# A change to a kernel

A Trainium2 kernel in Tile for eight cores. Each change is traced through the code before it is run; then its result is given, and at the end why.

## The inputs

From the reference program:

~~~python
D_MODEL = 1024
BATCH = 1
SEQ = 512
DEPTH = 1
HEAD_DIM = 64
MIX_WIDTH = D_MODEL
GROUP_WIDTH = MIX_WIDTH // 4
CONV_WIDTH = 3
POOL_WINDOWS = (2, 4, 8, 16)
POOL_GROUP = GROUP_WIDTH // len(POOL_WINDOWS)
DSA_HEADS = GROUP_WIDTH // HEAD_DIM
IDX_HEADS = 8
IDX_DIM = 64
DSA_TOPK_MAX = 256
MOBA_HEADS = GROUP_WIDTH // HEAD_DIM
MOBA_BLOCK = 256
MOBA_TOPB_MAX = 3
REL_BUCKETS = 32
REL_MAX_DIST = 128
N_ATTN_HEADS = DSA_HEADS + MOBA_HEADS
D_FF = -(-8 * D_MODEL // (3 * 256)) * 256
PLE_DIM = 256
Q_BLOCK = 128
MOBA_Q_BLOCK = 64
RMS_EPS = 1e-6
SPLIT_SIZES = (GROUP_WIDTH, GROUP_WIDTH, GROUP_WIDTH,
               GROUP_WIDTH,
               GROUP_WIDTH, GROUP_WIDTH, GROUP_WIDTH, IDX_HEADS * IDX_DIM, IDX_DIM, IDX_HEADS,
               GROUP_WIDTH, GROUP_WIDTH, GROUP_WIDTH)
IN_COLS = sum(SPLIT_SIZES)
kernel_name = "hybrid_conv_pool_dsa_moba_trunk"
_drawn_inputs = setup_float32
def setup_float32(seed: int = 0) -> dict:
    key = jax.random.key(0)
    ks = jax.random.split(key, 20)
    f32 = jnp.float32
    def nrm(k, shape, scale):
        return jax.random.normal(k, shape, f32) * scale
    def gain(k, shape):
        return 1.0 + 0.05 * jax.random.normal(k, shape, f32)
    return {
        "x": nrm(ks[0], (BATCH, SEQ, D_MODEL), 1.0),
        "p": nrm(ks[1], (DEPTH, BATCH, SEQ, PLE_DIM), 1.0),
        "rel_bias": nrm(ks[2], (N_ATTN_HEADS, REL_BUCKETS), 0.5),
        "g_mix_pre": gain(ks[3], (DEPTH, D_MODEL)),
        "w_in": nrm(ks[4], (DEPTH, D_MODEL, IN_COLS), D_MODEL ** -0.5),
        "conv_w": nrm(ks[5], (DEPTH, CONV_WIDTH, GROUP_WIDTH), CONV_WIDTH ** -0.5),
        "pool_w": nrm(ks[6], (DEPTH, len(POOL_WINDOWS), POOL_GROUP, POOL_GROUP), POOL_GROUP ** -0.5),
        "pool_scale": gain(ks[7], (DEPTH, GROUP_WIDTH)),
        "w_out": nrm(ks[8], (DEPTH, MIX_WIDTH, D_MODEL), MIX_WIDTH ** -0.5),
        "g_mix_post": gain(ks[9], (DEPTH, D_MODEL)),
        "g_ffn_pre": gain(ks[10], (DEPTH, D_MODEL)),
        "w_gate_up": nrm(ks[11], (DEPTH, D_MODEL, 2 * D_FF), D_MODEL ** -0.5),
        "w_down": nrm(ks[12], (DEPTH, D_FF, D_MODEL), D_FF ** -0.5),
        "g_ffn_post": gain(ks[13], (DEPTH, D_MODEL)),
        "g_ple": gain(ks[14], (DEPTH, D_MODEL)),
        "w_ple_gate": nrm(ks[15], (DEPTH, D_MODEL, D_MODEL), D_MODEL ** -0.5),
        "w_ple_proj": nrm(ks[16], (DEPTH, PLE_DIM, D_MODEL), PLE_DIM ** -0.5),
    }
def setup_float32(seed=0):
    import zlib
    import numpy as np
    out = dict(_drawn_inputs(seed))
    spreads = {}
    factors = {'g_ple': 23.858}
    for name, (base, spread) in spreads.items():
        noise = np.random.default_rng([zlib.crc32(name.encode()), seed]).standard_normal(out[name].shape)
        drawn = base * np.exp(spread * noise) if base else spread * noise
        out[name] = __import__('jax').numpy.asarray(drawn.astype(out[name].dtype))
    for name, factor in factors.items():
        out[name] = (out[name] * factor).astype(out[name].dtype)
    return out
def setup_inputs():
    return {k: jnp.asarray(v).astype(jnp.bfloat16) for k, v in setup_float32(0).items()}
~~~

## The kernel

This version passes the check below. Lines that stand in the diff are not repeated here, as marked.

~~~python
import math
import ml_dtypes
import numpy as np
import concourse.bass as bass
from concourse import mybir
F32 = mybir.dt.float32
BF = mybir.dt.bfloat16
I32 = mybir.dt.int32
ALU = mybir.AluOpType
AF = mybir.ActivationFunctionType
AX = mybir.AxisListType.X
GRP = [list(range(8))]
NEG = -1.0e30
EPS = 1e-6
def input_shard_spec():
    return {}
def _bucket(n):
    n = np.maximum(n, 0)
    nf = np.maximum(n, 1).astype(np.float32)
    large = 16 + (np.log(nf / np.float32(16)) / np.float32(math.log(8.0)) * np.float32(16)).astype(np.int32)
    return np.where(n < 16, n, np.minimum(large, 31))
def _consts():
    bf = ml_dtypes.bfloat16
    c = {}
    i = np.arange(1024)
    d = 511 - i
    oh = np.zeros((33, 1024), np.float32)
    oh[_bucket(d), i] = 1.0
# ... lines 29 to 43 stand in the diff
        for k in range(8):
            t = 64 * k + np.arange(64)
            cm[k, 64 * h:64 * h + 64] = np.where(s[None] <= t[:, None], 1e-30, NEG)
    c["cm"] = cm.reshape(1024, 256).astype(bf)
    ic = np.zeros((8, 128, 2, 64), np.float32)
    for k in range(8):
        t = 64 * k + np.arange(64)
        for g, w in enumerate((2, 4, 8, 16)):
            ic[k, (g % 2) * 64:(g % 2) * 64 + 64, g // 2] = 1.0 / np.minimum(t + 1, w)
    c["ic"] = ic.reshape(1024, 128)
    return c
def kernel(tc, ins, outs):
    nc = tc.nc
    with (
        tc.sbuf_pool(name="sb", bufs=1) as P,
        tc.sbuf_pool(name="wk", bufs=2) as W,
        tc.psum_pool(name="ps", bufs=1) as PS,
        tc.tile_pool(name="dr", bufs=1, space=bass.MemoryType.DRAM) as DR,
        tc.manual_schedule(),
    ):
        _body(tc, nc, ins, outs[0], P, W, PS, DR)
def _body(tc, nc, ins, out, P, W, PS, DR):
    consts = {k: nc.inline_tensor(v, name="k_" + k) for k, v in _consts().items()}
    V, S, G, T = nc.vector, nc.scalar, nc.gpsimd, nc.tensor
    x, w_in = ins["x"][0], ins["w_in"][0]
    def bank(i, name, dt=F32):
        return PS.tile([128, 512 if dt == F32 else 1024], dt, name=name, tag=f"b{i}")
    def sb(name, shape, dt=BF):
        return P.tile(shape, dt, name=name)
    def after(dma, inst):
# ... lines 74 to 242 stand in the diff
        rl = sb(f"rl{m}", [128, 512])
        if m % 2:
            V.tensor_scalar(out=rl[:], in0=pl[:], scalar1=0.0, scalar2=None, op0=ALU.max)
        else:
            S.activation(out=rl[:], in_=pl[:], func=AF.Relu)
        rls.append(rl)
    for m in range(4):
        for h in range(2):
            T.matmul(psc[64 * h:64 * h + 64, 0:256], lhsT=D[:, m, :], rhs=rls[m][:, 256 * h:256 * h + 256],
                     start=False, stop=m == 3, skip_group_check=True)
# ... lines 253 to 265 stand in the diff
    pown = sb("pown", [64, 256])
    nc.sync.dma_start(out=pown[:], in_=ins["p"][0, 0, bass.ds(pid * 64, 64), :])
    hb = sb("hb", [128, 4, 512])
    bap = bvd[:]
    for h in range(2):
        nc.sync.dma_start(out=hb[64 * h:64 * h + 64],
                          in_=bass.AP(bap.tensor, bap.offset + h * 1024 + 448 - pid * 64,
                                      [[1, 64], [2048, 4], [1, 512]]))
    wo = sb("wo", [128, 8, 1024])
    wod = ins["w_out"][0].rearrange("(k p) f -> p k f", p=128)
    pw = sb("pw", [128, 2, 64])
    for h in range(2):
        G.dma_start(out=pw[64 * h:64 * h + 64], in_=ins["pool_w"][0].rearrange("(j g) c d -> g c j d", g=2)[h])
    wrk = sb("wrk", [128, 256], F32)
    def topk(rounds):
        for r in rounds:
            cur = sc if r == 0 else wrk
            V.max(out=ext[:, 1 + 8 * r:9 + 8 * r], in_=cur[:])
            if r < 15:
                V.match_replace(out=wrk[:], in_to_replace=ext[:, 1 + 8 * r:9 + 8 * r], in_values=cur[:],
                                imm_value=-3.0e38)
    kall = sb("kall", [64, 8, 512])
    qall = sb("qall", [64, 8, 64])
# ... lines 289 to 316 stand in the diff
        cc.wait_inc(cc.sems[3], 16, acquire=[zr[:]])
    for q in range(4):
        d = nc.sync.dma_start(out=wo[:, 2 * q:2 * q + 2], in_=wod[:, 2 * q:2 * q + 2])
        if q == 0:
            after(d, zev)
    wgu = sb("wgu", [128, 2, 8, 352])
    gud = ins["w_gate_up"][0].rearrange("(k p) f -> p k f", p=128)
    for q in range(2):
        for h in range(2):
            nc.sync.dma_start(out=wgu[:, h, 4 * q:4 * q + 4],
                              in_=gud[:, 4 * q:4 * q + 4, bass.ds(pid * 352 + 2816 * h, 352)])
    wdn = sb("wdn", [128, 3, 1024])
# ... lines 329 to 335 stand in the diff
    S.copy(out=gv[:], in_=pvc[:, 0:40])
    def gB(n, a=0, b=8):
        return gv[:, 8 * n + a:8 * n + b].unsqueeze(2).to_broadcast([128, b - a, 64])
    yT = sb("yT", [128, 8, 64])
    def logits(i, p, last):
        a = bank(i, "att")
        T.matmul(a[:], lhsT=J2, rhs=hb[:, p, :], start=True, stop=False, skip_group_check=True)
        for h in range(2):
            T.matmul(a[64 * h:64 * h + 64, :], lhsT=qall[:, 2 * p + h, :], rhs=kall[:, 2 * p + h, :],
                     start=False, stop=last, skip_group_check=True)
        return a
    st = {}
    def soft1(p, a):
        mx = W.tile([128, 1], F32, name="mx")
        V.tensor_reduce(out=mx[:], in_=a[:], axis=AX, op=ALU.max, negate=True)
        pr = W.tile([128, 512], BF, name="pr")
        sm = W.tile([128, 1], F32, name="sm")
        S.activation(out=pr[:], in_=a[:], func=AF.Exp, bias=mx[:], accum_out=sm[:])
        st[p] = pr, sm
    def soft2(p):
        rc = W.tile([128, 1], F32, name="rc")
        V.reciprocal(out=rc[:], in_=st[p][1][:])
# ... lines 358 to 392 stand in the diff
    G.tensor_tensor(out=s4[:, :, 3:80], in0=s2[:, :, 3:80], in1=s2[:, :, 1:78], op=ALU.add)
    s8 = sb("s8", [128, 80], F32)
# ... lines 395 to 407 stand in the diff
        G.tensor_tensor(out=pd[sl, g // 2, :], in0=s[sl, 16:80], in1=ic[sl, g // 2, :], op=ALU.mult)
    pdb = sb("pdb", [128, 2, 64])
    G.tensor_tensor(out=pdb[:], in0=pd[:], in1=zr[:, 6:8, 16:80], op=ALU.subtract)
# ... lines 411 to 417 stand in the diff
            T.matmul(pp[sl, 64 * j:64 * j + 64], lhsT=pw[sl, j, :], rhs=pdb[sl, j, :], start=True, stop=True)
# ... lines 419 to 429 stand in the diff
            T.matmul(pmx[:, 64 * m:64 * m + 64], lhsT=wo[:, kt, 128 * m:128 * m + 128], rhs=yT[:, kt, :],
                     start=start and m == 0, stop=stop, skip_group_check=True)
    for n, kt in enumerate((6, 7, 2, 3, 0, 1)):
        wout(kt, n == 0, False)
    V.tensor_copy(out=bext[0:64, 1:129], in_=ext[64:128, 1:129])
    V.tensor_copy(out=bext[64:128, 1:129], in_=ext[0:64, 1:129])
    mn = sb("mn", [128, 129], F32)
    bx = bext[:]
    V.tensor_tensor(out=mn[:], in0=ext[:], in1=bass.AP(bx.tensor, bx.offset + 128, [list(bx.ap[0]), [-1, 129]]),
                    op=ALU.min)
    thr = sb("thr", [128, 1], F32)
# ... lines 441 to 456 stand in the diff
        S.activation(out=sq[:], in_=src, func=AF.Square)
        pn = bank(i, "pn")
        for m in range(8):
            T.matmul(pn[:, 0:64], lhsT=ones[:], rhs=sq[:, m, :], start=m == 0, stop=m == 7)
        ln = W.tile([128, 64], F32, name="ln")
        S.activation(out=ln[:], in_=pn[:, 0:64], func=AF.Ln, scale=1.0 / 1024, bias=eps[:])
# ... lines 463 to 490 stand in the diff
    for i, (a, b) in enumerate(CH):
        for m in range(3):
            for h in range(2):
                for k in range(a, b):
# ... lines 495 to 509 stand in the diff
    wpg = sb("wpg", [128, 8, 1024])
    pgd = ins["w_ple_gate"][0].rearrange("(k p) f -> p k f", p=128)
    for q in range(4):
        nc.sync.dma_start(out=wpg[:, 2 * q:2 * q + 2], in_=pgd[:, 2 * q:2 * q + 2])
    S.preload_act_table_set("natural_log_exp_and_others")
    MC = ((0, 3), (3, 6), (6, 8))
    fp = [sb(f"fp{c}", [128, 8, b - a, 64]) for c, (a, b) in enumerate(MC)]
    fr = [sb(f"fr{c}", [128, 8, b - a, 64]) for c, (a, b) in enumerate(MC)]
    pfs = bank(6, "pfs")
    with tc.collective(replica_groups=GRP, shared_outs=[f[:] for f in fr], sems=3) as cc:
        pf = {}
        def down(m, kts):
            if m not in pf:
                pf[m] = bank((7, 0, 1, 2, 3, 7, 0, 1)[m], "pf")
            for kt in kts:
                n = NM[kt]
                T.matmul(pf[m][:], lhsT=wdn[0:n, kt, 128 * m:128 * m + 128], rhs=hid[0:n, kt, :], start=kt == 0,
                         stop=kt == 2)
        def fev(m):
            c = [i for i, (a, b) in enumerate(MC) if a <= m < b][0]
            o = fp[c][:, :, m - MC[c][0], :]
            src = pf[m][:].rearrange("p (s f) -> p s f", s=8)
            if m % 2:
                V.tensor_copy(out=o, in_=src)
            else:
                S.copy(out=o, in_=src)
            if m + 1 == MC[c][1]:
                cc.remote_dma_broadcast_einops(fr[c][:], fp[c][:], remote_sem=cc.sems[c],
                                               rearrange="R p S m f -> S p R m f")
        for m in range(5):
            down(m, (0, 1))
        for m in range(5):
            down(m, (2,))
            fev(m)
        for m in range(5, 8):
            down(m, (0, 1, 2))
            fev(m)
        ppo = bank(4, "ppo", BF)
        for k in range(2):
            T.transpose(ppo[:, 64 * k:64 * k + 64], pown[:, 128 * k:128 * k + 128], ident[0:64, 0:64])
        poT = sb("poT", [128, 2, 64])
        S.copy(out=poT[:].rearrange("p k f -> p (k f)"), in_=ppo[:, 0:128])
        ppw = bank(5, "ppw")
        for k in range(2):
            for h in range(2):
                T.matmul(ppw[64 * h:64 * h + 64, :], lhsT=poT[:, k, :], rhs=wpp[:, k, 512 * h:512 * h + 512],
                         start=k == 0, stop=k == 1, skip_group_check=True)
        pwh = sb("pwh", [128, 512])
        S.mul(out=pwh[:], in_=ppw[:], mul=0.5)
        for c, (a, b) in enumerate(MC):
            cc.wait_inc(cc.sems[c], 16, acquire=[fr[c][:]])
# ... lines 561 to 578 stand in the diff
        for c in range(2):
            sl = slice(256 * c, 256 * c + 256)
            pgl = bank(c, "pgl")
            for k in range(8):
                for h in range(2):
# ... lines 584 to 591 stand in the diff
            cc.remote_dma_broadcast_einops(fall[c][:], fin[c][:], remote_sem=cc.sems[c], repeat="R p f -> S p R f")
        for c in range(2):
            cc.wait_inc(cc.sems[c], 16, acquire=[fall[c][:]])
    od = out[0].rearrange("(r p) (h c f) -> c h p r f", p=64, h=2, c=2)
    for c in range(2):
        nc.sync.dma_start(out=od[c, 0], in_=fall[c][0:64])
        nc.scalar.dma_start(out=od[c, 1], in_=fall[c][64:128])
~~~

## The check

Each version is built for the chip and then run in the instruction-level simulator with its race detector on. The run must end, and the outputs must be finite and agree with the reference within bounds. A version can fail by a data race, a semaphore race, a deadlock, NaN or inf, wrong values, a read of memory that it has not written, or a refusal by the build. The simulator fills memory that was never written with NaN and refuses most reads of bytes that still belong to an earlier tile. Tile gives a tile its slot at its first write; tiles of one tag take their slots in the order in which the code first writes them, while other ready work may be reordered; a deadlock over slots is found when the kernel is built. The race detector takes semaphore waits and drains, with what follows from them, as order. Queue order serves between TensorE's matmuls and transposes, except in the row-tile case below; on another engine it does not order a compute instruction's write after an earlier compute instruction's read, whatever the distance. It also counts as data races, when nothing orders them, two engines on one PSUM bank and 32-partition quadrant, reads included; two matmuls from different row tiles of one tiling mode into one bank and quadrant; and two Pool instructions in which different Q7 cores both read or both write the same 16 partitions, the cores being counted from each operand's start partition. A wait on an engine's compute instruction covers its earlier compute instructions. Most reads of SBUF or PSUM bytes last written under another tensor's name are refused, padding included.

## Change 1, to the kernel above

~~~diff
--- before.py
+++ after.py
@@ -29,15 +29,12 @@
     oh[:, d < 0] = 0.0
     oh[32, d < 0] = NEG
     c["oh"] = oh.astype(bf)
-    eye = np.eye(128, dtype=np.float32)
     e64 = np.eye(64, dtype=np.float32)
     z = np.zeros((64, 64), np.float32)
     j64 = e64[::-1]
     j2 = np.block([[j64, z], [z, j64]])
-    e0 = np.block([[e64, e64], [z, z]])
-    e1 = np.block([[z, z], [e64, e64]])
-    st = np.concatenate([e64, e64], 0)
-    c["mats"] = np.concatenate([eye, j2, e0, e1, st], 1).astype(bf)
+    ee = np.block([[e64, e64], [e64, e64]])
+    c["mats"] = np.concatenate([j2, ee], 1).astype(bf)
     cm = np.zeros((8, 128, 256), np.float32)
     for h in range(2):
         s = 256 * h + np.arange(256)
@@ -74,169 +71,139 @@
         tc.add_manual_dep(dma.ins, inst.ins.name,
                           mybir.DependencyInfo(mybir.DependencyClass.Sync, mybir.DependencyReason.DATA),
                           reason="hold the load back")
-    mats = sb("mats", [128, 576])
-    S.dma_start(out=mats[:], in_=consts["mats"][:, :])
-    ident, J2, E0, E1, st2 = (mats[:, 0:128], mats[:, 128:256], mats[:, 256:384], mats[:, 384:512], mats[:, 512:576])
     gpr = sb("gpr", [8, 128])
     S.dma_start(out=gpr[:], in_=ins["g_mix_pre"][0].rearrange("(k p) -> k p", p=128))
+    S.preload_act_table_set("natural_log_exp_and_others")
     wkd = w_in.rearrange("(k p) f -> p k f", p=128)
-    wik = sb("wik", [128, 8, 72])
-    S.dma_start(out=wik[:], in_=wkd[:, :, 2304:2376])
-    S.preload_act_table_set("natural_log_exp_and_others")
     xa = sb("xa", [128, 4, 1024])
     for j in range(4):
         nc.sync.dma_start(out=xa[:, j, :], in_=x[128 * j:128 * j + 128, :])
+    wik = sb("wik", [128, 8, 72])
+    nc.sync.dma_start(out=wik[:], in_=wkd[:, :, 2304:2376])
+    wiq = sb("wiq", [128, 8, 512])
+    for q in range(4):
+        nc.sync.dma_start(out=wiq[:, 2 * q:2 * q + 2], in_=wkd[:, 2 * q:2 * q + 2, 1792:2304])
     pid = nc.sync.partition_id()
-    xo = sb("xo", [64, 1024])
-    nc.sync.dma_start(out=xo[:], in_=x[bass.ds(pid * 64, 64), :])
-    wiq = sb("wiq", [128, 8, 512])
+    tpid = T.partition_id()
+    own = bass.ds(tpid * 64, 64)
     cm = sb("cm", [128, 256])
     nc.sync.dma_start(out=cm[:], in_=consts["cm"][bass.ds(pid * 128, 128), :])
-    for q in range(2):
-        nc.sync.dma_start(out=wiq[:, 4 * q:4 * q + 4], in_=wkd[:, 4 * q:4 * q + 4, 1792:2304])
     ones = sb("ones", [128, 128])
     G.memset(ones[:], 1.0)
-    zwin = sb("zwin", [128, 8, 80])
-    G.memset(zwin[:, 0, 0:16], 0.0)
-    eps = sb("eps", [128, 1], F32)
-    G.memset(eps[:], EPS)
+    idt = sb("idt", [128, 128])
+    G.affine_select(out=idt[:], in_=ones[:], pattern=[[-1, 128]], compare_op=ALU.is_equal, fill=0.0, base=0,
+                    channel_multiplier=1)
+    ident = idt[:]
+    onesf = sb("onesf", [128, 128], F32)
+    G.memset(onesf[:], 32.0)
     nhalf = sb("nhalf", [128, 1], F32)
     G.memset(nhalf[:], -0.5)
     qs = sb("qs", [128, 1], F32)
     G.memset(qs[:], 1.0)
     G.memset(qs[0:64], 0.125)
+    zwin = sb("zwin", [128, 8, 80])
+    G.memset(zwin[:, 0, 0:16], 0.0)
+    eps = sb("eps", [128, 1], F32)
+    G.memset(eps[:], EPS)
     ext = sb("ext", [128, 129], F32)
     G.memset(ext[:, 0:1], 3.0e38)
     bext = sb("bext", [128, 129], F32)
     G.memset(bext[:, 0:1], 3.0e38)
     relT = sb("relT", [33, 8])
     G.memset(relT[32:33, :], 1.0)
-    relb = sb("relb", [8, 32])
-    G.dma_start(out=relb[:], in_=ins["rel_bias"][:, :])
-    oh = sb("oh", [33, 1024])
-    G.dma_start(out=oh[:], in_=consts["oh"][:, :])
     code = sb("code", [128, 256], I32)
     for h in range(2):
         G.iota(code[64 * h:64 * h + 64, :], pattern=[[-1, 256]], base=511 - 256 * h, channel_multiplier=0)
-    vecs = sb("vecs", [40, 128])
-    for n, g in enumerate(("g_mix_post", "g_ffn_pre", "g_ffn_post", "g_ple")):
-        G.dma_start(out=vecs[8 * n:8 * n + 8], in_=ins[g][0].rearrange("(k p) -> k p", p=128))
-    G.dma_start(out=vecs[32:34], in_=ins["pool_scale"][0].rearrange("(k p) -> k p", p=128))
-    G.dma_start(out=vecs[34:40], in_=ins["conv_w"][0].rearrange("w (k p) -> (w k) p", p=128))
-    warm = bank(7, "warm")
-    for i in range(20):
-        T.matmul(warm[:, 0:128], lhsT=ones[:], rhs=ones[:], start=True, stop=True)
+    def warm(i, n):
+        w = bank(i, "warm")
+        for _ in range(n):
+            T.matmul(w[:, 0:128], lhsT=ones[:], rhs=ones[:], start=True, stop=True)
+    warm(7, 16)
     pg = bank(4, "pg", BF)
     T.transpose(pg[:, 0:8], gpr[:], ident[0:8, 0:8])
     gp = sb("gp", [128, 8], F32)
     V.tensor_copy(out=gp[:], in_=pg[:, 0:8])
-    gp32 = sb("gp32", [128, 8], F32)
-    V.tensor_scalar(out=gp32[:], in0=gp[:], scalar1=32.0, scalar2=None, op0=ALU.mult)
     ss = sb("ss", [128, 4], F32)
     rs = sb("rs", [128, 4], F32)
+    rsx = sb("rsx", [128, 4], F32)
     junk = sb("junk", [128, 1024])
-    junk2 = sb("junk2", [128, 1024])
     xg = sb("xg", [128, 8, 512])
     pik = bank(5, "pik")
-    ik = sb("ik", [128, 512])
-    def sumsq(j):
-        if j % 2:
-            V.scalar_tensor_tensor(out=junk2[:], in0=xa[:, j, :], scalar=1.0, in1=xa[:, j, :], op0=ALU.mult,
-                                   op1=ALU.mult, accum_out=ss[:, j:j + 1])
-        else:
-            S.activation(out=junk[:], in_=xa[:, j, :], func=AF.Square, accum_out=ss[:, j:j + 1])
+    prs = bank(6, "prs")
+    px = []
+    for j in range(4):
+        b = bank(j, f"px{j}", BF)
+        for k in range(8):
+            T.transpose(b[:, 128 * k:128 * k + 128], xa[:, j, 128 * k:128 * k + 128], ident)
+        px.append(b[:].rearrange("p (k f) -> p k f", k=8))
+        S.activation(out=junk[:], in_=xa[:, j, :], func=AF.Square, accum_out=ss[:, j:j + 1])
         G.tensor_scalar(out=ss[:, j:j + 1], in0=ss[:, j:j + 1], scalar1=1024 * EPS, scalar2=None, op0=ALU.add)
         G.tensor_tensor(out=rs[:, j:j + 1], in0=ss[:, j:j + 1], in1=nhalf[:], op=ALU.pow)
-    dgs = {}
-    def diag(j):
-        hi, lo = W.tile([128, 128], BF, name="dgh"), W.tile([128, 128], BF, name="dgl")
-        V.tensor_scalar(out=hi[:], in0=ident, scalar1=rs[:, j:j + 1], scalar2=None, op0=ALU.mult)
-        V.scalar_tensor_tensor(out=lo[:], in0=ident, scalar=rs[:, j:j + 1], in1=hi[:], op0=ALU.mult, op1=ALU.subtract)
-        dgs[j] = hi, lo
-    pxs = {}
-    def turn(j):
-        for h in range(2):
-            pxs[j, h] = b = bank(2 * (j % 2) + h, f"px{j}{h}")
-            for k in range(4):
-                for n, d in enumerate(dgs[j]):
-                    T.matmul(b[:, 128 * k:128 * k + 128], lhsT=xa[:, j, 512 * h + 128 * k:512 * h + 128 * k + 128],
-                             rhs=d[:], start=n == 0, stop=n == 1)
-    def evac(j):
+        G.tensor_scalar(out=rsx[:, j:j + 1], in0=rs[:, j:j + 1], scalar1=32.0, scalar2=None, op0=ALU.mult)
+    def evac(j, n):
         sl = slice(128 * j, 128 * j + 128)
-        V.tensor_tensor(out=xg[:, 0:4, sl], in0=pxs[j, 0][:].rearrange("p (k f) -> p k f", k=4),
-                        in1=gp32[:, 0:4].unsqueeze(2).to_broadcast([128, 4, 128]), op=ALU.mult)
-        for k in range(4):
-            S.activation(out=xg[:, 4 + k, sl], in_=pxs[j, 1][:, 128 * k:128 * k + 128], func=AF.Identity,
-                         scale=gp32[:, 4 + k:5 + k])
+        V.tensor_tensor(out=xg[:, 0:n, sl], in0=px[j][:, 0:n], in1=gp[:, 0:n].unsqueeze(2).to_broadcast([128, n, 128]),
+                        op=ALU.mult)
+        for k in range(n, 8):
+            S.activation(out=xg[:, k, sl], in_=px[j][:, k], func=AF.Identity, scale=gp[:, k:k + 1])
     def ikmm(j):
         sl = slice(128 * j, 128 * j + 128)
         for k in range(8):
             for h in range(2):
                 T.matmul(pik[64 * h:64 * h + 64, sl], lhsT=wik[:, k, 0:64], rhs=xg[:, k, sl], start=k == 0,
                          stop=k == 7, skip_group_check=True)
-    sumsq(0)
-    sumsq(1)
-    sumsq(2)
-    diag(0)
-    turn(0)
-    diag(1)
-    turn(1)
-    sumsq(3)
-    evac(0)
-    diag(2)
-    evac(1)
-    diag(3)
-    turn(2)
-    turn(3)
+    def rbc(j):
+        dg = W.tile([128, 128], F32, name="dg")
+        V.tensor_scalar(out=dg[:], in0=ident, scalar1=rs[:, j:j + 1], scalar2=None, op0=ALU.mult)
+        T.matmul(prs[:, 128 * j:128 * j + 128], lhsT=onesf[:], rhs=dg[:], start=True, stop=True)
+    evac(0, 8)
+    evac(1, 8)
+    evac(2, 8)
     ikmm(0)
-    pxo = bank(4, "pxo", BF)
+    ikmm(1)
+    evac(3, 4)
+    rbc(0)
+    rbc(1)
+    rbc(2)
+    rbc(3)
+    ikmm(2)
+    ikmm(3)
+    rB = sb("rB", [128, 512], F32)
+    S.copy(out=rB[:], in_=prs[:])
+    ik = sb("ik", [128, 512])
+    V.tensor_tensor(out=ik[:], in0=pik[:], in1=rB[:], op=ALU.mult)
+    relb = sb("relb", [8, 32])
+    S.dma_start(out=relb[:], in_=ins["rel_bias"][:, :])
+    oh = sb("oh", [33, 1024])
+    S.dma_start(out=oh[:], in_=consts["oh"][:, :])
+    piw = bank(4, "piw")
     for k in range(8):
-        T.transpose(pxo[:, 64 * k:64 * k + 64], xo[:, 128 * k:128 * k + 128], ident[0:64, 0:64])
-    pxo3 = pxo[:, 0:512].rearrange("p (k f) -> p k f", k=8)
-    xog = sb("xog", [128, 8, 64])
-    V.tensor_tensor(out=xog[:], in0=pxo3, in1=gp[:].unsqueeze(2).to_broadcast([128, 8, 64]), op=ALU.mult)
-    evac(2)
-    evac(3)
-    ikmm(1)
-    piq = bank(6, "piq")
-    for k in range(8):
-        for h in range(2):
-            T.matmul(piq[64 * h:64 * h + 64, 256:264], lhsT=xog[:, k, :], rhs=wik[:, k, 64:72], start=k == 0,
-                     stop=k == 7, skip_group_check=True)
+        T.matmul(piw[0:64, 0:8], lhsT=xg[:, k, own], rhs=wik[:, k, 64:72], start=k == 0, stop=k == 7)
     iw = sb("iw", [128, 8], F32)
-    S.copy(out=iw[:], in_=piq[:, 256:264])
+    S.copy(out=iw[0:64], in_=piw[0:64, 0:8])
+    S.copy(out=iw[64:128], in_=piw[0:64, 0:8])
     D = sb("D", [128, 4, 64])
     for h in range(2):
         sl = slice(64 * h, 64 * h + 64)
-        G.tensor_tensor(out=D[sl], in0=st2[sl].unsqueeze(1).to_broadcast([64, 4, 64]),
+        G.tensor_tensor(out=D[sl], in0=idt[sl, sl].unsqueeze(1).to_broadcast([64, 4, 64]),
                         in1=iw[sl, h::2].unsqueeze(2).to_broadcast([64, 4, 64]), op=ALU.mult)
-    ikmm(2)
-    ikmm(3)
-    S.copy(out=ik[:, 0:256], in_=pik[:, 0:256])
-    V.tensor_copy(out=ik[:, 256:512], in_=pik[:, 256:512])
-    piq2 = bank(1, "piq2")
+    piq = bank(1, "piq")
     for k in range(8):
         for m in range(4):
-            T.matmul(piq2[:, 64 * m:64 * m + 64], lhsT=wiq[:, k, 128 * m:128 * m + 128], rhs=xog[:, k, :],
+            T.matmul(piq[:, 64 * m:64 * m + 64], lhsT=wiq[:, k, 128 * m:128 * m + 128], rhs=xg[:, k, own],
                      start=k == 0 and m == 0, stop=k == 7, skip_group_check=True)
     iq = sb("iq", [128, 4, 64])
-    S.copy(out=iq[:].rearrange("p m f -> p (m f)"), in_=piq2[:, 0:256])
-    prl = bank(4, "prl", BF)
-    T.transpose(prl[0:32, 0:8], relb[:], ident[0:8, 0:8])
-    S.copy(out=relT[0:32, :], in_=prl[0:32, 0:8])
-    bvs = sb("bvs", [8, 1024])
-    for h in range(2):
-        pb = bank(4 + 2 * h, "pb")
-        T.matmul(pb[0:8, :], lhsT=relT[:], rhs=oh[:, 512 * h:512 * h + 512], start=True, stop=True)
-        if h:
-            V.tensor_copy(out=bvs[:, 512 * h:512 * h + 512], in_=pb[0:8, :])
-        else:
-            S.copy(out=bvs[:, 512 * h:512 * h + 512], in_=pb[0:8, :])
+    S.copy(out=iq[:].rearrange("p m f -> p (m f)"), in_=piq[:, 0:256])
+    vecs = sb("vecs", [40, 128])
+    for n, g in enumerate(("g_mix_post", "g_ffn_pre", "g_ffn_post", "g_ple")):
+        G.dma_start(out=vecs[8 * n:8 * n + 8], in_=ins[g][0].rearrange("(k p) -> k p", p=128))
+    G.dma_start(out=vecs[32:34], in_=ins["pool_scale"][0].rearrange("(k p) -> k p", p=128))
+    G.dma_start(out=vecs[34:40], in_=ins["conv_w"][0].rearrange("w (k p) -> (w k) p", p=128))
     psc = bank(7, "psc")
     T.matmul(psc[:, 0:256], lhsT=ident, rhs=cm[:], start=True, stop=False, skip_group_check=True)
     rls = []
     for m in range(4):
-        pl = bank((0, 2, 3, 1)[m], "pl")
+        pl = bank((0, 2, 3, 5)[m], "pl")
         for h in range(2):
             sl = slice(64 * h, 64 * h + 64)
             T.matmul(pl[sl, :], lhsT=iq[sl, m, :], rhs=ik[sl, :], start=True, stop=True)
@@ -253,13 +220,26 @@
     sc = sb("sc", [128, 256], F32)
     V.scalar_tensor_tensor(out=sc[:].bitcast(I32), in0=psc[:, 0:256].bitcast(I32), scalar=-512, in1=code[:],
                            op0=ALU.bitwise_and, op1=ALU.bitwise_or)
+    prl = bank(4, "prl", BF)
+    T.transpose(prl[0:32, 0:8], relb[:], ident[0:8, 0:8])
+    S.copy(out=relT[0:32, :], in_=prl[0:32, 0:8])
+    bvs = sb("bvs", [8, 1024])
+    for h in range(2):
+        pb = bank(6 if h else 1, "pb")
+        T.matmul(pb[0:8, :], lhsT=relT[:], rhs=oh[:, 512 * h:512 * h + 512], start=True, stop=True)
+        S.copy(out=bvs[:, 512 * h:512 * h + 512], in_=pb[0:8, :])
     bvd = DR.tile([8, 1024], BF, name="bvd")
+    wz = sb("wz", [128, 8, 128])
+    nc.sync.dma_start(out=wz[:], in_=wkd[:, :, bass.ds(pid * 128, 128)])
     hoff = pid * 64 + (pid >= 4) * 1096
     wqkv = sb("wqkv", [128, 8, 3, 64])
     for j in range(3):
         nc.sync.dma_start(out=wqkv[:, :, j, :], in_=wkd[:, :, bass.ds(hoff + 1024 + 256 * j, 64)])
-    wz = sb("wz", [128, 8, 128])
-    nc.sync.dma_start(out=wz[:], in_=wkd[:, :, bass.ds(pid * 128, 128)])
+    mats = sb("mats", [128, 256])
+    nc.sync.dma_start(out=mats[:], in_=consts["mats"][:, :])
+    J2, E0, E1 = mats[:, 0:128], mats[0:64, 128:256], mats[64:128, 128:256]
+    xo = sb("xo", [64, 1024])
+    nc.sync.dma_start(out=xo[:], in_=x[bass.ds(pid * 64, 64), :])
     nc.sync.dma_start(out=bvd[:], in_=bvs[:])
     ic = sb("ic", [128, 2, 64], F32)
     nc.sync.dma_start(out=ic[:].rearrange("p a b -> p (a b)"), in_=consts["ic"][bass.ds(pid * 128, 128), :])
@@ -289,28 +269,33 @@
     vall = sb("vall", [128, 8, 4, 64])
     zr = sb("zr", [128, 8, 80])
     with tc.collective(replica_groups=GRP, shared_outs=[qall[:], kall[:], vall[:], zr[:]], sems=4) as cc:
-        pqk = bank(0, "pqk")
+        pz = bank(0, "pz")
+        for k in range(8):
+            T.matmul(pz[:], lhsT=wz[:, k, :], rhs=xg[:, k, :], start=k == 0, stop=k == 7)
+        zf = sb("zf", [128, 512], F32)
+        S.copy(out=zf[:], in_=pz[:])
+        G.tensor_tensor(out=zwin[:, :, 16:80], in0=zf[:].rearrange("p (s f) -> p s f", s=8),
+                        in1=rB[:].rearrange("p (s f) -> p s f", s=8), op=ALU.mult)
+        G.tensor_copy(out=zwin[:, 1:8, 0:16], in_=zwin[:, 0:7, 64:80])
+        cc.remote_dma_broadcast_einops(zr[:], zwin[:], remote_sem=cc.sems[3], rearrange="R p S f -> S p R f")
+        pqk = bank(2, "pqk")
         for k in range(8):
             T.matmul(pqk[:], lhsT=wqkv[:, k, 0:2, :], rhs=xg[:, k, :], start=k == 0, stop=k == 7)
+        topk(range(0, 4))
         qk = sb("qk", [128, 512])
-        S.activation(out=qk[:], in_=pqk[:], func=AF.Identity, scale=qs[:])
+        V.scalar_tensor_tensor(out=qk[:], in0=pqk[:], scalar=qs[:], in1=rB[:], op0=ALU.mult, op1=ALU.mult)
         cc.remote_dma_broadcast_einops(kall[:], qk[64:128, :], remote_sem=cc.sems[0], repeat="R p f -> S p R f")
         cc.remote_dma_broadcast_einops(qall[:], qk[0:64, :].rearrange("p (s f) -> p s f", s=8),
                                        remote_sem=cc.sems[1], rearrange="R p S f -> S p R f")
-        pv = bank(2, "pv")
+        pv = bank(3, "pv")
         for j in range(4):
             for k in range(8):
                 T.matmul(pv[:, 64 * j:64 * j + 64], lhsT=xg[:, k, 128 * j:128 * j + 128], rhs=wqkv[:, k, 2, :],
                          start=k == 0, stop=k == 7)
         vv = sb("vv", [128, 4, 64])
-        S.copy(out=vv[:].rearrange("p a b -> p (a b)"), in_=pv[:, 0:256])
+        for j in range(4):
+            zev = S.activation(out=vv[:, j], in_=pv[:, 64 * j:64 * j + 64], func=AF.Identity, scale=rsx[:, j:j + 1])
         cc.remote_dma_broadcast_einops(vall[:], vv[:], remote_sem=cc.sems[2], repeat="R p j f -> S p R j f")
-        pz = bank(3, "pz")
-        for k in range(8):
-            T.matmul(pz[:], lhsT=wz[:, k, :], rhs=xg[:, k, :], start=k == 0, stop=k == 7)
-        zev = S.copy(out=zwin[:, :, 16:80], in_=pz[:].rearrange("p (s f) -> p s f", s=8))
-        G.tensor_copy(out=zwin[:, 1:8, 0:16], in_=zwin[:, 0:7, 64:80])
-        cc.remote_dma_broadcast_einops(zr[:], zwin[:], remote_sem=cc.sems[3], rearrange="R p S f -> S p R f")
         cc.wait_inc(cc.sems[0], 16, acquire=[kall[:]])
         cc.wait_inc(cc.sems[1], 16, acquire=[qall[:]])
         cc.wait_inc(cc.sems[2], 16, acquire=[vall[:]])
@@ -329,7 +314,6 @@
     wdd = ins["w_down"][0]
     nc.sync.dma_start(out=wdn[:, 0:2], in_=wdd[bass.ds(pid * 352, 256), :].rearrange("(k p) f -> p k f", p=128))
     nc.sync.dma_start(out=wdn[0:96, 2], in_=wdd[bass.ds(pid * 352 + 256, 96), :])
-    topk(range(0, 7))
     pvc = bank(1, "pvc", BF)
     T.transpose(pvc[:, 0:40], vecs[:], ident[0:40, 0:40])
     gv = sb("gv", [128, 40], F32)
@@ -358,35 +342,35 @@
         dgb = W.tile([128, 128], BF, name="dgb")
         V.tensor_scalar(out=dgb[:], in0=ident, scalar1=rc[:], scalar2=None, op0=ALU.mult)
         st[p] += (dgb,)
-    def av(p, i):
+    def av1(p, i, eng=None):
         pr, _, dgb = st[p]
         pt = bank(i, "pt")
         for t in range(4):
             T.matmul(pt[:, 128 * t:128 * t + 128], lhsT=pr[:, 128 * t:128 * t + 128], rhs=dgb[:], start=True,
                      stop=True)
         ptb = W.tile([128, 4, 2, 64], BF, name="ptb")
-        S.copy(out=ptb[:].rearrange("p a b c -> p (a b c)"), in_=pt[:])
+        if eng is V:
+            V.tensor_copy(out=ptb[:].rearrange("p a b c -> p (a b c)"), in_=pt[:])
+        else:
+            S.copy(out=ptb[:].rearrange("p a b c -> p (a b c)"), in_=pt[:])
+        st[p] += (ptb,)
+    def av2(p, i):
+        ptb = st[p][3]
         po = bank(i, "po")
         for t in range(4):
             for h in range(2):
                 T.matmul(po[64 * h:64 * h + 64, 0:64], lhsT=vall[:, 2 * p + h, t, :], rhs=ptb[:, t, h, :],
                          start=t == 0, stop=t == 3, skip_group_check=True)
         S.copy(out=yT[:, 4 + p, :], in_=po[:, 0:64])
-    a2 = logits(3, 2, True)
-    a3 = logits(4, 3, True)
-    att = [logits(5, 0, False), logits(6, 1, False)]
-    soft1(2, a2)
-    topk([7])
-    soft1(3, a3)
-    topk([8])
-    soft2(2)
-    topk([9])
-    soft2(3)
-    topk(range(10, 16))
-    av(2, 0)
-    av(3, 1)
     zh = sb("zh", [128, 2, 80], F32)
     G.tensor_tensor(out=zh[:], in0=zr[:, 2:4, :], in1=zr[:, 0:2, :], op=ALU.mult)
+    ct = []
+    for w in range(3):
+        t = sb(f"ct{w}", [128, 2, 64], F32)
+        for k in range(2):
+            S.activation(out=t[:, k], in_=zh[:, k, 14 + w:78 + w], func=AF.Identity,
+                         scale=gv[:, 34 + 2 * w + k:35 + 2 * w + k])
+        ct.append(t)
     s2 = sb("s2", [128, 2, 80], F32)
     G.tensor_tensor(out=s2[:, :, 1:80], in0=zr[:, 6:8, 1:80], in1=zr[:, 6:8, 0:79], op=ALU.add)
     s4 = sb("s4", [128, 2, 80], F32)
@@ -395,13 +379,6 @@
     G.tensor_tensor(out=s8[:, 7:80], in0=s4[:, 1, 7:80], in1=s4[:, 1, 3:76], op=ALU.add)
     s16 = sb("s16", [128, 80], F32)
     G.tensor_tensor(out=s16[:, 15:80], in0=s8[:, 15:80], in1=s8[:, 7:72], op=ALU.add)
-    ct = []
-    for w in range(3):
-        t = sb(f"ct{w}", [128, 2, 64], F32)
-        for k in range(2):
-            S.activation(out=t[:, k], in_=zh[:, k, 14 + w:78 + w], func=AF.Identity,
-                         scale=gv[:, 34 + 2 * w + k:35 + 2 * w + k])
-        ct.append(t)
     pd = sb("pd", [128, 2, 64], F32)
     for g, s in enumerate((s2[:, 0, :], s4[:, 0, :], s8[:], s16[:])):
         sl = slice(64 * (g % 2), 64 * (g % 2) + 64)
@@ -411,7 +388,23 @@
     G.tensor_tensor(out=ct[0][:], in0=ct[0][:], in1=ct[1][:], op=ALU.add)
     G.tensor_tensor(out=ct[0][:], in0=ct[0][:], in1=ct[2][:], op=ALU.add)
     G.tensor_tensor(out=yT[:, 0:2, :], in0=ct[0][:], in1=zr[:, 4:6, 16:80], op=ALU.mult)
-    pp = bank(2, "pp")
+    a2 = logits(4, 2, True)
+    a3 = logits(1, 3, True)
+    att = [logits(5, 0, False), logits(6, 1, False)]
+    topk(range(4, 8))
+    soft1(2, a2)
+    topk([8])
+    soft1(3, a3)
+    topk([9])
+    soft2(2)
+    topk([10])
+    soft2(3)
+    topk(range(11, 16))
+    av1(2, 0)
+    av1(3, 2)
+    av2(2, 0)
+    av2(3, 2)
+    pp = bank(3, "pp")
     for j in range(2):
         for h in range(2):
             sl = slice(64 * h, 64 * h + 64)
@@ -419,11 +412,18 @@
     for j in range(2):
         S.activation(out=yT[:, 2 + j, :], in_=pp[:, 64 * j:64 * j + 64], func=AF.Identity,
                      scale=gv[:, 32 + j:33 + j])
-    pxo2 = bank(3, "pxo2", BF)
+    pxo2 = bank(1, "pxo2", BF)
     for k in range(8):
         T.transpose(pxo2[:, 64 * k:64 * k + 64], xo[:, 128 * k:128 * k + 128], ident[0:64, 0:64])
     xoT = sb("xoT", [128, 8, 64])
     S.copy(out=xoT[:], in_=pxo2[:, 0:512].rearrange("p (k f) -> p k f", k=8))
+    xog = sb("xog", [128, 8, 64])
+    G.tensor_tensor(out=xog[:], in0=xoT[:], in1=gB(1), op=ALU.mult)
+    gg = sb("gg", [128, 16], F32)
+    G.tensor_tensor(out=gg[:, 0:8], in0=gv[:, 0:8], in1=gv[:, 8:16], op=ALU.mult)
+    G.tensor_tensor(out=gg[:, 8:16], in0=gv[:, 16:24], in1=gv[:, 24:32], op=ALU.mult)
+    def ggB(n):
+        return gg[:, 8 * n:8 * n + 8].unsqueeze(2).to_broadcast([128, 8, 64])
     pmx = bank(7, "pmx")
     def wout(kt, start, stop):
         for m in range(8):
@@ -441,16 +441,20 @@
     V.tensor_reduce(out=thr[:], in_=mn[:], axis=AX, op=ALU.max)
     mneg = sb("mneg", [128, 256])
     V.tensor_scalar(out=mneg[:], in0=sc[:], scalar1=thr[:], scalar2=NEG, op0=ALU.is_lt, op1=ALU.mult)
+    warm(3, 40)
     for p in (0, 1):
-        T.matmul(att[p][:, 0:256], lhsT=E0, rhs=mneg[:], start=False, stop=True, skip_group_check=True)
-        T.matmul(att[p][:, 256:512], lhsT=E1, rhs=mneg[:], start=False, stop=True, skip_group_check=True)
+        T.matmul(att[p][:, 0:256], lhsT=E0, rhs=mneg[0:64], start=False, stop=True, skip_group_check=True)
+        T.matmul(att[p][:, 256:512], lhsT=E1, rhs=mneg[64:128], start=False, stop=True, skip_group_check=True)
+    warm(3, 24)
     soft1(0, att[0])
     soft1(1, att[1])
     soft2(0)
     soft2(1)
-    av(0, 0)
+    av1(0, 0)
+    av1(1, 1, V)
+    av2(0, 0)
+    av2(1, 1)
     wout(4, False, False)
-    av(1, 1)
     wout(5, False, True)
     def rstd(src, name, i):
         sq = W.tile([128, 8, 64], BF, name="sq")
@@ -463,28 +467,31 @@
         rb = sb(name, [128, 64])
         S.activation(out=rb[:], in_=ln[:], func=AF.Exp, scale=-0.5)
         return rb[:].unsqueeze(1).to_broadcast([128, 8, 64])
-    def resid(src, n, base, name, i):
-        t1 = W.tile([128, 8, 64], BF, name="t1")
-        rb = rstd(src, name + "r", i)
-        V.tensor_tensor(out=t1[:], in0=src, in1=gB(n), op=ALU.mult)
+    CH = ((0, 2), (2, 8))
+    x1g = [sb(f"x1g{i}", [128, b - a, 64]) for i, (a, b) in enumerate(CH)]
+    hall = [sb(f"hall{i}", [128, 8, b - a, 64]) for i, (a, b) in enumerate(CH)]
+    hr = sb("hr", [128, 8, 64])
+    with tc.collective(replica_groups=GRP, shared_outs=[h[:] for h in hall] + [hr[:]], sems=3) as cc:
+        mix = pmx[:].rearrange("p (m f) -> p m f", m=8)
+        rb = rstd(mix, "r1", 2)
+        u = sb("u1", [128, 8, 64])
+        V.tensor_tensor(out=u[:], in0=mix, in1=ggB(0), op=ALU.mult)
+        warm(3, 24)
+        for i, (a, b) in enumerate(CH):
+            V.tensor_tensor(out=u[:, a:b], in0=u[:, a:b], in1=rb[:, a:b], op=ALU.mult)
+            V.tensor_tensor(out=x1g[i][:], in0=u[:, a:b], in1=xog[:, a:b], op=ALU.add)
+            cc.remote_dma_broadcast_einops(hall[i][:], x1g[i][:], remote_sem=cc.sems[i], repeat="R p k f -> S p R k f")
+        t1 = sb("t1a", [128, 8, 64])
+        V.tensor_tensor(out=t1[:], in0=mix, in1=gB(0), op=ALU.mult)
         V.tensor_tensor(out=t1[:], in0=t1[:], in1=rb, op=ALU.mult)
-        o = sb(name, [128, 8, 64])
-        V.tensor_tensor(out=o[:], in0=t1[:], in1=base[:], op=ALU.add)
-        return o
-    x1 = resid(pmx[:].rearrange("p (m f) -> p m f", m=8), 0, xoT, "x1", 2)
-    t1 = W.tile([128, 8, 64], BF, name="t1")
-    rb = rstd(x1[:], "h2r", 3)
-    V.tensor_tensor(out=t1[:], in0=x1[:], in1=gB(1), op=ALU.mult)
-    S.preload_act_table(AF.Tanh)
-    CH = ((0, 2), (2, 8))
-    h2 = [sb(f"h2_{i}", [128, b - a, 64]) for i, (a, b) in enumerate(CH)]
-    hall = [sb(f"hall{i}", [128, 8, b - a, 64]) for i, (a, b) in enumerate(CH)]
-    with tc.collective(replica_groups=GRP, shared_outs=[h[:] for h in hall], sems=2) as cc:
-        for i, (a, b) in enumerate(CH):
-            V.tensor_tensor(out=h2[i][:], in0=t1[:, a:b], in1=rb[:, a:b], op=ALU.mult)
-            cc.remote_dma_broadcast_einops(hall[i][:], h2[i][:], remote_sem=cc.sems[i], repeat="R p k f -> S p R k f")
+        x1 = sb("x1", [128, 8, 64])
+        V.tensor_tensor(out=x1[:], in0=t1[:], in1=xoT[:], op=ALU.add)
+        rb2 = rstd(x1[:], "r2", 3)
+        S.preload_act_table(AF.Tanh)
+        cc.remote_dma_broadcast_einops(hr[:], rb2[:, 0], remote_sem=cc.sems[2], repeat="R p f -> S p R f")
         for i in range(2):
             cc.wait_inc(cc.sems[i], 16, acquire=[hall[i][:]])
+        cc.wait_inc(cc.sems[2], 16, acquire=[hr[:]])
     hid = sb("hid", [128, 3, 512])
     NM = (128, 128, 96)
     pgu = [(bank(2 * m, f"pgt{m}"), bank(2 * m + 1, f"put{m}")) for m in range(3)]
@@ -495,15 +502,22 @@
                     T.matmul(pgu[m][h][0:NM[m], :], lhsT=wgu[:, h, k, 128 * m:128 * m + NM[m]], rhs=hall[i][:, :, k - a, :],
                              start=k == 0, stop=k == 7, skip_group_check=True)
     hold = None
+    hrf = hr[:].rearrange("p r f -> p (r f)")
     for m in range(3):
         n = NM[m]
+        ga = W.tile([128, 512], F32, name="ga")
+        V.tensor_tensor(out=ga[0:n], in0=pgu[m][0][0:n, :], in1=hrf[0:n], op=ALU.mult)
         th = W.tile([128, 512], BF, name="th")
-        t = S.activation(out=th[0:n], in_=pgu[m][0][0:n, :], func=AF.Tanh, scale=0.5)
+        t = S.activation(out=th[0:n], in_=ga[0:n], func=AF.Tanh, scale=0.5)
         hold = hold or t
+        gr = W.tile([128, 512], BF, name="gr")
+        V.tensor_tensor(out=gr[0:n], in0=ga[0:n], in1=hrf[0:n], op=ALU.mult)
         ta = W.tile([128, 512], BF, name="ta")
-        V.scalar_tensor_tensor(out=ta[0:n], in0=th[0:n], scalar=1.0, in1=pgu[m][0][0:n, :], op0=ALU.add, op1=ALU.mult)
+        V.scalar_tensor_tensor(out=ta[0:n], in0=th[0:n], scalar=1.0, in1=gr[0:n], op0=ALU.add, op1=ALU.mult)
         V.scalar_tensor_tensor(out=hid[0:n, m, :], in0=ta[0:n], scalar=0.5, in1=pgu[m][1][0:n, :], op0=ALU.mult,
                                op1=ALU.mult)
+    x1c = sb("x1c", [128, 8, 64])
+    G.tensor_tensor(out=x1c[:], in0=x1[:], in1=gB(3), op=ALU.mult)
     wpp = sb("wpp", [128, 2, 1024])
     d = nc.sync.dma_start(out=wpp[:], in_=ins["w_ple_proj"][0].rearrange("(k p) f -> p k f", p=128))
     after(d, hold)
@@ -561,18 +575,37 @@
     for c, (a, b) in enumerate(MC):
         for r in range(8):
             T.matmul(pfs[:, 64 * a:64 * b], lhsT=ident, rhs=fr[c][:, r], start=r == 0, stop=r == 7)
-    x2 = resid(pfs[:].rearrange("p (m f) -> p m f", m=8), 2, x1, "x2", 2)
-    t1 = W.tile([128, 8, 64], BF, name="t1")
-    rb = rstd(x2[:], "h3r", 3)
-    V.tensor_tensor(out=t1[:], in0=x2[:], in1=gB(3), op=ALU.mult)
+    f = pfs[:].rearrange("p (m f) -> p m f", m=8)
+    rb = rstd(f, "r3", 2)
+    S.preload_act_table(AF.Tanh)
+    u = sb("u2", [128, 8, 64])
+    V.tensor_tensor(out=u[:], in0=f, in1=ggB(1), op=ALU.mult)
+    t1 = sb("t1b", [128, 8, 64])
+    warm(3, 24)
+    V.tensor_tensor(out=u[:], in0=u[:], in1=rb, op=ALU.mult)
     h3 = sb("h3", [128, 8, 64])
-    V.tensor_tensor(out=h3[:], in0=t1[:], in1=rb, op=ALU.mult)
-    S.preload_act_table(AF.Tanh)
+    V.tensor_tensor(out=h3[:], in0=u[:], in1=x1c[:], op=ALU.add)
+    V.tensor_tensor(out=t1[:], in0=f, in1=gB(2), op=ALU.mult)
+    V.tensor_tensor(out=t1[:], in0=t1[:], in1=rb, op=ALU.mult)
+    x2 = sb("x2", [128, 8, 64])
+    V.tensor_tensor(out=x2[:], in0=t1[:], in1=x1[:], op=ALU.add)
+    sq3 = sb("sq3", [128, 8, 64])
+    V.tensor_tensor(out=sq3[:], in0=x2[:], in1=x2[:], op=ALU.mult)
+    pn3 = bank(2, "pn3")
     px2 = bank(4, "px2")
-    for m in range(8):
-        h = m // 4
-        T.matmul(px2[64 * h:64 * h + 64, 128 * (m % 4):128 * (m % 4) + 128], lhsT=x2[:, m, :], rhs=ident,
-                 start=True, stop=True)
+    ms3 = sb("ms3", [128, 1], F32)
+    r3 = sb("r3", [128, 1], F32)
+    def rows():
+        for k in range(8):
+            for h in range(2):
+                T.matmul(pn3[64 * h:64 * h + 64, 0:1], lhsT=sq3[:, k, :], rhs=ones[:, 0:1], start=k == 0, stop=k == 7,
+                         skip_group_check=True)
+        V.tensor_scalar(out=ms3[:], in0=pn3[:, 0:1], scalar1=4.0 / 1024, scalar2=4 * EPS, op0=ALU.mult, op1=ALU.add)
+        G.tensor_tensor(out=r3[:], in0=ms3[:], in1=nhalf[:], op=ALU.pow)
+        for m in range(8):
+            h = m // 4
+            T.matmul(px2[64 * h:64 * h + 64, 128 * (m % 4):128 * (m % 4) + 128], lhsT=x2[:, m, :], rhs=ident,
+                     start=True, stop=True)
     fin = [sb(f"fin{c}", [128, 256]) for c in range(2)]
     fall = [sb(f"fall{c}", [128, 8, 256]) for c in range(2)]
     with tc.collective(replica_groups=GRP, shared_outs=[f[:] for f in fall], sems=2) as cc:
@@ -584,8 +617,10 @@
                     T.matmul(pgl[64 * h:64 * h + 64, 0:256], lhsT=h3[:, k, :],
                              rhs=wpg[:, k, 512 * h + 256 * c:512 * h + 256 * c + 256],
                              start=k == 0, stop=k == 7, skip_group_check=True)
+            if c == 0:
+                rows()
             tg = W.tile([128, 256], BF, name="tg")
-            S.activation(out=tg[:], in_=pgl[:, 0:256], func=AF.Tanh, scale=0.5)
+            S.activation(out=tg[:], in_=pgl[:, 0:256], func=AF.Tanh, scale=r3[:])
             gpw = W.tile([128, 256], F32, name="gpw")
             V.scalar_tensor_tensor(out=gpw[:], in0=tg[:], scalar=1.0, in1=pwh[:, sl], op0=ALU.add, op1=ALU.mult)
             V.tensor_tensor(out=fin[c][:], in0=gpw[:], in1=px2[:, sl], op=ALU.add)
~~~

### Trace

1. The hunks, in order.
 - Consts: `mats` shrinks to `[j2, ee]`, width 256.
 - Head: `idt` is built by `G.affine_select`; `onesf` and `rsx` are new; `warm(i, n)` becomes a helper; the x transposes go to banks 0-3 and unnormalised `xg` is evacuated; row scales go through `prs` (b6) into `rB`; `piw` (b4) and `piq` (b1) read `xg[:, k, own]`.
 - Bias: `prl`, `pb` (b1, b6) and `bvs` come after `sc`; `mats` and `xo` load late, with E0 and E1 as 64-partition slices.
 - First collective: `pz` goes first, and `rB`/`rsx` are applied on evacuation.
 - Attention: `av` splits into `av1` and `av2`, the banks move, and the `topk` rounds are redistributed.
 - Mask matmuls: K = 64 operands.
 - Residuals: `x1g` is sent unnormalised, `hr` goes on a third semaphore, and the FFN applies `hrf`.
 - Tail: `x1c`, `h3`, `rows()` and `tg` with scale `r3`.

2. Constants. `idt` keeps `ones` where p - f = 0 and fills 0 elsewhere, so it is the 128 identity. The former `st2[sl]` was e64 on either half; `idt[sl, sl]` for sl = 0:64 and for 64:128 is e64 too. J2 is columns 0:128, as laid out by `np.concatenate([j2, ee], 1)`. Every partition of `mats` is loaded before `logits` reads it. This closes.

3. Scaling. `ss` holds the sum plus 1024·EPS, and `rs` = ss^-0.5 = rstd/32. `rbc` multiplies a diagonal of `rs` by `onesf` = 32, so column t of `prs` is rstd on all 128 partitions; j = 0..3 fills columns 0:512 before `S.copy(out=rB[:], in_=prs[:])`. `rsx` is 32·rs per token row, matching the layout of `pv` (token on the partition). Is the missing rstd in `iq` and `iw` harmful? Each is a positive factor per query row, relu is homogeneous, and the top-k comparison is within a row. The mask terms 1e-30 and NEG keep their roles. No fault follows.

4. Partitions of `iw`. `piw[0:64, 0:8]` is written by T and copied by `S.copy(out=iw[64:128], in_=piw[0:64, 0:8])`. ScalarE reads PSUM at start 0 and writes SBUF at start 64; the passing code already shifts halves in `bext`, on VectorE. `iw` is whole before `D`. Pool's new inputs, `zf`, `rB`, `xoT`, `gv`, `x1` and `ms3` among them, are all SBUF. No Pool operand is in PSUM.

5. Slots, one buffer per tag.
 - b0: px0, pl, pz, then pt and po.
 - b1: px1, piq, pl is not here (it moved to b5), pb, pvc, a3, pxo2, then pt and po of head 1.
 - b2: px2, pl, pqk, pt and po of head 3, then pn.
 - b3: px3, pl, pv, pp, warm, then pn.
 - b4: pg, piw, prl, a2.
 - b5: pik, pl, att0. b6: prs, pb, att1. b7: warm, psc, pmx. The lists stop at the FFN.
 Each earlier tile's last reader comes earlier in the code than its successor's first writer; for example a3's reader `soft1(3, a3)` precedes `pxo2`. `psc` is read into `sc` before `pmx` starts. `ptb` has two buffers: `av1(2)` and `av1(3)` take both, and `av2` frees both before `av1(0)`. No slot cycle appears.

6. Collectives. The FFN collective has `sems=3`; indices 0, 1 and 2 each get one broadcast and one `wait_inc(..., 16)`. `hr` is in `shared_outs`. `zev` is now the last `vv` activation, so `after(d, zev)` still names an instruction. Within one collective no semaphore is shared by two waits.

7. FFN algebra. `ga` = gate·r, `gr` = ga·r, and hid = 0.5(1+th)·gr·up, so up's r is carried by `gr`. The sent `x1g` = mix·g0·g1·rb + xoT·g1 equals x1·g1. In the tail, h3 = f·g2·g3·rb + x1·g3 = x2·g3; `r3` = (4·ms + 4·EPS)^-0.5 = rstd/2, which replaces the former 0.5 in tanh. Values agree up to bf16 rounding.

8. Row tiles of the small matmuls. In `pl`, `lhsT=iq[sl, m, :]` writes `pl[sl, :]`: h = 0 is rows 0:64 into partitions 0:64, and h = 1 is rows 64:128 into 64:128. The quadrants are disjoint, so the row tiles never meet. `pp` follows the same pattern. `pn3` and `px2` use K = 128, a single row position. These close.

9. The mask matmuls. Now `E0 = mats[0:64, 128:256]` and `E1 = mats[64:128, 128:256]`. The lines are `T.matmul(att[p][:, 0:256], lhsT=E0, rhs=mneg[0:64], ...)` and `T.matmul(att[p][:, 256:512], lhsT=E1, rhs=mneg[64:128], ...)`. The numbers: E0 has K = 64 from partition 0 and M = 128; E1 has K = 64 from partition 64 and M = 128. The row positions are 0 and 64 in one 64-row tiling mode. Both outputs cover partitions 0:128, hence all four quadrants. `att[0]` is one tile [128, 512] fp32 = 2 KiB per partition, exactly bank 5; columns 0:256 and 256:512 are its two halves. For p = 1 the same holds in bank 6.

10. Could the disjoint columns save it? The Trainium skill's PSUM page says that two TensorE writes from different row tiles of one tiling mode into one bank and quadrant raise the collision, and that software must synchronise them; the unit is bank and quadrant, not address. Could queue order save it? The check states that queue order serves between TensorE instructions except across row tiles. Is there a wait between them? For p = 0 the E1 matmul directly follows the E0 one; both read `mneg`, which the first has already waited for, and `mats`, loaded long before. `warm(3, 40)` sits before the loop and `warm(3, 24)` after it, so neither lies between. Nothing orders the pair.

11. Did the former code have this? The former E0 and E1 were [128, 128] with zero halves and `rhs=mneg[:]`, so both used K = 128 at row 0: one row tile, for which queue order was enough. The zero padding removed by the change is what kept them in one tile. The arithmetic is unchanged, since ee supplies the same nonzero rows.

12. Weighing. Steps 2 to 8 give no earlier fault on the printed lines. Steps 9 and 10 give an unordered pair in bank 5, all quadrants, on every schedule, repeated in bank 6. Race detection precedes any comparison of values, so the forecast is a data race at the mask matmuls.

Verdict before the run: it fails with a data race (chance of passing: 5 in 100).

### Result

The version was refused by the build.

~~~text
ValueError: Not enough space for pool "wk" with 21.1875 kb per partition, max_allocated=0 in MemoryType.SB. There was 19.875 kb per partition left
Pool allocated at kernel.py:67
~~~

## Trying a fix

The message says that pool "wk" wants 21.1875 kb per partition where 19.875 kb is left. Its tags, two buffers each, recount exactly: ga 4096 bytes; pr, ptb, sq, th, gr, ta and gpw 2048 each; dg and tg 1024 each; ln and dgb 512 each; mx, sm and rc 64 each: 21696 bytes. The change's `ga`, `gr` and `dg` set it off, beside its larger permanent pool. A repair must free 1344 bytes. `gpw` is first written in the tail, after the last use of `ga`, so one tag can serve both and frees 2048. The build stopped before the race of steps 9 and 10 could show; the patch cures it with E0 and E1 at K = 128, which costs 256 more bytes in `mats`.

~~~diff
--- before.py
+++ after.py
@@ -34,6 +34,7 @@
     j64 = e64[::-1]
     j2 = np.block([[j64, z], [z, j64]])
-    ee = np.block([[e64, e64], [e64, e64]])
-    c["mats"] = np.concatenate([j2, ee], 1).astype(bf)
+    e0 = np.block([[e64, e64], [z, z]])
+    e1 = np.block([[z, z], [e64, e64]])
+    c["mats"] = np.concatenate([j2, e0, e1], 1).astype(bf)
     cm = np.zeros((8, 128, 256), np.float32)
     for h in range(2):
@@ -236,7 +237,7 @@
     for j in range(3):
         nc.sync.dma_start(out=wqkv[:, :, j, :], in_=wkd[:, :, bass.ds(hoff + 1024 + 256 * j, 64)])
-    mats = sb("mats", [128, 256])
+    mats = sb("mats", [128, 384])
     nc.sync.dma_start(out=mats[:], in_=consts["mats"][:, :])
-    J2, E0, E1 = mats[:, 0:128], mats[0:64, 128:256], mats[64:128, 128:256]
+    J2, E0, E1 = mats[:, 0:128], mats[:, 128:256], mats[:, 256:384]
     xo = sb("xo", [64, 1024])
     nc.sync.dma_start(out=xo[:], in_=x[bass.ds(pid * 64, 64), :])
@@ -444,6 +445,6 @@
     warm(3, 40)
     for p in (0, 1):
-        T.matmul(att[p][:, 0:256], lhsT=E0, rhs=mneg[0:64], start=False, stop=True, skip_group_check=True)
-        T.matmul(att[p][:, 256:512], lhsT=E1, rhs=mneg[64:128], start=False, stop=True, skip_group_check=True)
+        T.matmul(att[p][:, 0:256], lhsT=E0, rhs=mneg[:], start=False, stop=True, skip_group_check=True)
+        T.matmul(att[p][:, 256:512], lhsT=E1, rhs=mneg[:], start=False, stop=True, skip_group_check=True)
     warm(3, 24)
     soft1(0, att[0])
@@ -506,5 +507,5 @@
     for m in range(3):
         n = NM[m]
-        ga = W.tile([128, 512], F32, name="ga")
+        ga = W.tile([128, 512], F32, name="ga", tag="ga")
         V.tensor_tensor(out=ga[0:n], in0=pgu[m][0][0:n, :], in1=hrf[0:n], op=ALU.mult)
         th = W.tile([128, 512], BF, name="th")
@@ -622,5 +623,5 @@
             tg = W.tile([128, 256], BF, name="tg")
             S.activation(out=tg[:], in_=pgl[:, 0:256], func=AF.Tanh, scale=r3[:])
-            gpw = W.tile([128, 256], F32, name="gpw")
+            gpw = W.tile([128, 256], F32, name="gpw", tag="ga")
             V.scalar_tensor_tensor(out=gpw[:], in0=tg[:], scalar=1.0, in1=pwh[:, sl], op0=ALU.add, op1=ALU.mult)
             V.tensor_tensor(out=fin[c][:], in0=gpw[:], in1=px2[:, sl], op=ALU.add)
~~~

The work pool falls to 19648 bytes, while the wider `mats` leaves 20096, so 448 bytes stay free. Each `gpw` follows the last reader of its `ga` slot in the code, hence no slot cycle, and it is written whole before it is read. The mask matmuls share one row tile again, and the zero halves add exact zeros. What remains is a fault that the refused build hid, such as in the register-held slices or in rounding. Chance of passing: 77 in 100.

The patched version passed the check.

The run confirms that the shortage is cured and that no race remains in the check; the patched version was not run on a chip. It bears out only the mend of the space: the race was never reported, and the padding of `E0` and `E1` was not shown to be needed. The patch gives up the K = 64 mask operands and 256 bytes of `mats`, and `gpw` now waits for the slots of `ga`.

## Why change 1 failed

The rule comes from the message: a pool must fit in what the pools before it left. Before the change slack protected these lines. The work pool grew by 4 KiB net, as `dg`, `ga` and `gr` replaced `dgh`, `dgl` and `t1`. The permanent pool grew by 9312 bytes net, with `rB`, `zf` and the new full-width residual tiles far above what `junk2` and the smaller `mats` saved. That is 13.09 KiB of growth against a former slack of about 11.78 KiB.

The second fault, found in the trace but never reported by a run, has its rule in the check: queue order does not serve between row tiles, and two row tiles of one tiling mode may not meet in one bank and quadrant unordered. The zero halves had kept both mask matmuls in one row tile.

On a chip. The build refuses this version, so no program exists and nothing reaches a chip.

The trace in hindsight. No step added up the space; that is the place not visited. Step 1 listed `onesf`, `rB`, `hr` and `x1c` without bytes, and step 5 counted PSUM banks and the two `ptb` buffers but no SBUF bytes. Growth was silently taken as harmless. The roughly 208 KiB usable that the Trainium skill's SBUF page gives, less the remainder in the message, puts the `sb` tiles at about 188 KiB, so with `wk` the kernel no longer fits.

Step 12 takes the silence of steps 2 to 8, which never checked SBUF space, to mean that no earlier fault exists. Its forecast, and the verdict of a data race, are therefore false: the build comes before the race detector.

The fault of steps 9 and 10 is separate. By the stated check, `rhs=mneg[0:64]` and `rhs=mneg[64:128]` use different row tiles on one bank, so a race is likely, but no run showed it: the build stopped first. The patched version lacks it, since `rhs=mneg[:]` with 128-partition `E0` and `E1` restores one row tile.

To carry over. When a change adds or widens tiles in a kernel near the SBUF limit, sum the pools in bytes, each tag at its largest tile and doubled where `bufs=2`, before examining races. A build refusal hides any race behind it.
